# A change to a kernel

A Trainium2 kernel in Tile. Each change is traced through the code before it is run; then its result is given, and at the end why.

## The inputs

From the reference program:

~~~python
D_MODEL = 1024
BATCH = 1
SEQ = 512
DEPTH = 1
HEAD_DIM = 128
HEADS_PER_GROUP = 4
ATTN_GROUPS = ((128, 1), (512, 4), (2048, 16))
N_ATTN_GROUPS = len(ATTN_GROUPS)
ATTN_HEADS = HEADS_PER_GROUP * N_ATTN_GROUPS
ATTN_QK_WIDTH = ATTN_HEADS * HEAD_DIM
ATTN_OUT_WIDTH = HEADS_PER_GROUP * HEAD_DIM
BLOCK = 128
ROPE_THETA = 500000.0
ROPE_DIM = HEAD_DIM // 4
SSM_WIDTH = 512
SSM_GROUP = 16
SSM_GROUPS = SSM_WIDTH // SSM_GROUP
SSM_STATE = 64
DT_MIN = 0.001
DT_MAX = 0.1
D_FF = -(-8 * D_MODEL // (3 * 256)) * 256
PLE_DIM = 256
EPS = 1e-6
IN_WIDTH = 3 * ATTN_QK_WIDTH + SSM_WIDTH + 2 * D_MODEL
kernel_name = "hybrid_dilated_attn_s5_gated_block"
~~~

The reference program's inputs, by name, type and shape:

~~~text
x: float32 [1, 512, 1024]
p: float32 [1, 1, 512, 256]
positions: int32 [1, 512]
g_mix: float32 [1, 1024]
w_in: float32 [1, 1024, 7168]
a_re: float32 [1, 32, 64]
a_im: float32 [1, 32, 64]
log_dt: float32 [1, 32]
b_re: float32 [1, 32, 64, 16]
b_im: float32 [1, 32, 64, 16]
c_re: float32 [1, 32, 16, 64]
c_im: float32 [1, 32, 16, 64]
d_skip: float32 [1, 32, 16]
w_attn_proj: float32 [1, 512, 1024]
w_glu_a: float32 [1, 512, 1024]
w_glu_b: float32 [1, 512, 1024]
w_out: float32 [1, 1024, 1024]
g_ffn: float32 [1, 1024]
w_ffn_gate: float32 [1, 1024, 2816]
w_ffn_up: float32 [1, 1024, 2816]
w_ffn_down: float32 [1, 2816, 1024]
w_ple_gate: float32 [1, 1024, 1024]
w_ple_proj: float32 [1, 256, 1024]
g_final: float32 [1024]
~~~

## The kernel

This version passes the check below. Parts that the changes do not touch are left out, as marked.

~~~python
import math
from contextlib import ExitStack
import numpy as np
import concourse.bass as bass
import concourse.tile as tile
from concourse import mybir
from concourse._compat import with_exitstack
F32 = mybir.dt.float32
F32R = mybir.dt.float32r
I32 = mybir.dt.int32
AF = mybir.ActivationFunctionType
ALU = mybir.AluOpType
AX = mybir.AxisListType
P = 128
T = 512
D = 1024
KD = D // P
NH = 4
NG = 3
HD = 128
QKW = 1536
SSMW = 512
DFF = 2816
PLE = 256
EPS = 1e-6
NEG = -1.0e30
O_U = 3 * QKW
O_GA = O_U + SSMW
O_GS = O_GA + D
SCALE = 1.0 / math.sqrt(HD)
MAGIC = 12582912.0
SLOT = 1024
NG_EARLY = 5
SLACK = 0.8
KINDS = ("scale", "front", "rotary", "first heads", "ssm", "last heads")
C_ID, C_MC, C_MP, C_M1, C_M2, C_E, C_INV, C_SGN, C_N = 0, 128, 256, 384, 512, 640, 656, 657, 658
def make_consts():
# ... lines 38 to 46 left out
    c[:32, C_E:C_E + 16] = np.tile(np.eye(16), (2, 1))
    inv = (500000.0 ** (-np.arange(16) * 2.0 / 32.0)).astype(np.float32)
    c[:, C_INV] = np.tile(inv, 8)
    c[:, C_SGN] = np.tile(np.repeat([-1.0, 1.0], 16), 4)
    return c
def _two_pi_parts():
    rest = 2.0 * math.pi
    parts = []
    for bits in (10, 23):
        q = math.floor(rest * 2.0**bits) / 2.0**bits
        parts.append(q)
        rest -= q
    parts.append(float(np.float32(rest)))
    return parts
TWO_PI = _two_pi_parts()
# ... lines 62 to 67 left out
):
    nc = tc.nc
    ctx.enter_context(tc.manual_schedule())
    pe_now = [0.0]
    ahead_now = [0.0]
    def now():
        return max(pe_now[0], ahead_now[0])
    ready = {}
    def tile_name(ap):
        return getattr(ap, "tensor", ap).name
    def extent(ap):
        t = getattr(ap, "tensor", ap)
        if t is ap or tile_name(ap).startswith(("us", "ks", "ys", "rot", "in_", "out_")):
            return (0, P, 0, 1 << 30)
        pitch = math.prod(t.shape[1:])
        p0, c0 = divmod(ap.offset, pitch)
        return (p0, p0 + ap.ap[0][1], c0, c0 + 1 + sum(abs(s) * (n - 1) for s, n in list(ap.ap)[1:]))
    def mark(ap, at):
        e = extent(ap)
        kept = [r for r in ready.get(tile_name(ap), ())
                if not (e[0] <= r[0][0] and r[0][1] <= e[1] and e[2] <= r[0][2] and r[0][3] <= e[3])]
        ready[tile_name(ap)] = kept + [(e, at)]
    def when(*aps):
        last = 0.0
        for a in aps:
            if hasattr(a, "free_size") and tile_name(a) in ready:
                e = extent(a)
                for r, at in ready[tile_name(a)]:
                    if at > last and r[0] < e[1] and e[0] < r[1] and r[2] < e[3] and e[2] < r[3]:
                        last = at
        return last
    def after(*aps, extra=SLACK):
        return max(0.0, when(*aps) - now() + extra)
    last_read = {}
    def in_psum(ap):
        return tile_name(ap).startswith(("mm", "aux"))
    class Engine:
        def __init__(self, eng, fixed, per, per1):
            self.eng, self.fixed, self.per, self.per1 = eng, fixed, per, per1
            self.free, self.last, self.func = 0.0, 0.0, None
        def __getattr__(self, name):
# ... lines 109 to 111 left out
            def call(dst, *args, **kw):
                per = self.per1 if name in ("tensor_scalar", "tensor_copy", "memset") else self.per
                ins = [a for a in (*args, *kw.values()) if hasattr(a, "free_size")]
                start = max(self.free, pe_now[0], when(*ins),
                            *(last_read.get(tile_name(a), 0.0) for a in ins if in_psum(a)))
                if name == "activation" and args[1] not in (AF.Copy, AF.Square, self.func):
                    self.func = args[1]
                    start += 1.3
                shared = self is pool or self is dve and sum(not in_psum(a) for a in ins) > 1
                cost = self.fixed + per * max(dst.free_size(), ins[0].free_size() if "reduce" in name else 0)
                if shared:
                    other = dve if self is pool else pool
                    if other.free > start:
                        start += 0.4 * other.last
                        if self is dve:
                            other.free += cost
                self.free, self.last = start + cost, cost
                mark(dst, self.free + 0.15)
                for a in ins:
                    if in_psum(a):
                        last_read[tile_name(a)] = self.free + 0.15
                return fn(dst, *args, **kw)
            return call
        def lag(self, extra=0.0):
            return max(0.0, self.free - now() + extra)
    dma_free = [0.0]
    def load(dst, src, eng=nc.sync):
        start = max(dma_free[0], pe_now[0], when(src))
        dma_free[0] = start + max(0.5, src.nbytes() / 3.6e5)
        scattered = tile_name(src).startswith(("us", "ks"))
        mark(dst, dma_free[0] + (6.0 if scattered else 2.0))
        eng.dma_start(dst, src)
    dve = Engine(nc.vector, 0.13, 0.00107, 0.0006)
    pool = Engine(nc.gpsimd, 0.2, 0.0023, 0.0023)
    sca = Engine(nc.scalar, 0.17, 0.00088, 0.00088)
    x, p, w_in = x[0], p[0, 0], w_in[0]
    w_attn_proj, w_glu_a, w_glu_b, w_out = w_attn_proj[0], w_glu_a[0], w_glu_b[0], w_out[0]
    w_ffn_gate, w_ffn_up, w_ffn_down = w_ffn_gate[0], w_ffn_up[0], w_ffn_down[0]
    w_ple_gate, w_ple_proj = w_ple_gate[0], w_ple_proj[0]
    out = out[0]
    x_r = x.rearrange("(i r) d -> r i d", r=4)
    p_r = p.rearrange("(i r) d -> r i d", r=4)
    out_r = out.rearrange("(i r) d -> r i d", r=4)
    cpool = ctx.enter_context(tc.tile_pool(name="cpool", bufs=1))
    wpool = ctx.enter_context(tc.tile_pool(name="wpool", bufs=1))
    psum = ctx.enter_context(tc.tile_pool(name="psum", bufs=1, space=bass.MemoryType.PSUM))
    dram = ctx.enter_context(tc.tile_pool(name="dram", bufs=1, space=bass.MemoryType.DRAM))
    apool = ctx.enter_context(tc.tile_pool(name="apool", bufs=1))
    uid = [0]
    def nm(s):
        uid[0] += 1
        return f"{s}_{uid[0]}"
    banks = {"mm": [], "aux": []}
    bank_free = {}
    def bank(tag):
        name = nm(tag)
        used = banks[tag]
        if len(used) >= 4:
            bank_free[name] = last_read.get(used[-4], 0.0)
        used.append(name)
        return psum.tile([P, 512], F32, tag=tag, name=name, bufs=4)
    def mm_ps():
        return bank("mm")
    def aux_ps():
        return bank("aux")
    def room(n=1):
        used = banks["aux"]
        return max([0.0] + [last_read.get(u, 0.0) - now() for u in used[-4:][:n]])
    chunks = []
    keys = []
    RAW_BUFS, HL_BUFS = 4, 3
    class Weights:
        def __init__(self):
            self.raw = {}
            self.hl = {}
            self.nd = 0
            self.ns = 0
            self.np = 0
        def dma(self):
            i = self.nd
            if i >= len(chunks):
                return
            self.nd += 1
            _, nk, n = chunks[i].shape
            t = wpool.tile([P, SLOT], F32, tag="raw", name=nm("raw"), bufs=RAW_BUFS)
            v = t[:, :nk * n].rearrange("p (k n) -> p k n", n=n)
            load(v, chunks[i])
            self.raw[i] = t
        def split(self):
# ... lines 201 to 209 left out
            hi = wp.tile([P, SLOT], F32R, tag="whi", name=nm("whi"), bufs=4 if end else HL_BUFS)
            lo = wp.tile([P, SLOT], F32R, tag="wlo", name=nm("wlo"), bufs=4 if end else HL_BUFS)
            sca.copy(hi[:, :sz], t[:, :sz])
            def low():
                dve.tensor_sub(lo[:, :sz], t[:, :sz], hi[:, :sz].bitcast(F32))
                while self.nd < min(i + 1 + RAW_BUFS, len(chunks)):
                    self.dma()
            defer(dve, low, hi)
            self.hl[i] = tuple(w[:, :sz].rearrange("p (k n) -> p k n", n=n) for w in (hi, lo))
        def get(self, key, more=1):
            i = self.np
            self.np += 1
            assert keys[i] == key, (keys[i], key)
            self.ahead(more)
            wh, wl = self.hl.pop(i)
            if tile_name(wl) not in ready:
                flush(True)
            return wh, wl
        def ahead(self, n):
            while self.ns < min(self.np + n, len(chunks)):
                self.split()
    ws = Weights()
    def wsrc(w, r0, nk, c0, n):
        return w[r0:r0 + nk * P, c0:c0 + n].rearrange("(k p) n -> p k n", p=P)
    def add(key, w, r0, nk, c0, n):
        keys.append(key)
        chunks.append(wsrc(w, r0, nk, c0, n))
    def add_qk(h):
        for g in range(NG):
            for o in (0, QKW, 2 * QKW)[:2 if g else 3]:
                add("qk", w_in, 0, KD, o + (g * NH + h) * HD, HD)
    def add_v(hp, g):
        for k in range(2):
            add("v", w_in, k * 512, 4, 2 * QKW + g * 512 + hp * 256, 256)
    gate_order = [(key, 2 * mp + j) for mp in range(4) for key in ("ga", "gs") for j in range(2)]
    PLAN = (("v", 0, 1), ("u", 0), ("u", 1), ("u", 2), ("u", 3), ("v2",),
# ... lines 246 to 265 left out
    HF = DFF // 2
    NF = HF // P
# ... lines 268 to 281 left out
    held = []
    def defer(eng, fn, *aps):
        held.append((eng, aps, fn))
    def flush(force=False):
        for item in list(held):
            eng, aps, fn = item
            if force or when(*aps) <= max(now(), eng.free):
                held.remove(item)
                fn()
    bg = []
    def spawn(gen, kind, delay=0.0):
        bg.append([now() + delay, gen, kind])
        bg.sort(key=lambda item: KINDS.index(item[2]))
    def tick(limit=3.0, kinds=KINDS, keys=()):
        flush()
        for item in [item for item in bg if item[2] in kinds]:
            while item[0] <= now() and dve.lag() < limit and sca.lag() < limit:
                if keys and done.issuperset(keys):
                    return
                try:
                    item[0] = next(item[1]) + now()
                except StopIteration:
                    bg.remove(item)
                    break
    done = set()
    def drain(*keys, kinds=KINDS):
        while bg and not (keys and done.issuperset(keys)):
            ahead_now[0] = max(now() + 0.05, min(i[0] for i in bg if i[2] in kinds))
            tick(1e9, kinds, keys)
        ahead_now[0] = 0.0
    def pe_step(ps, cost, *aps):
        pe_now[0] = max(pe_now[0], when(*aps), bank_free.get(tile_name(ps), 0.0)) + cost
        mark(ps, pe_now[0] + 0.13)
    def mmf(ps, lhsT, rhs, start=True, stop=True):
        pe_step(ps, max(0.0017 * rhs.free_size() + 0.01, 0.22), lhsT, rhs)
        nc.tensor.matmul(ps, lhsT=lhsT, rhs=rhs, start=start, stop=stop)
    def transpose(ps, src, n=P):
        pe_step(ps, 0.07, src)
        nc.tensor.transpose(ps, src, ident[:n, :n])
    def mm3(ps, lh, ll, rh, rl, start, stop):
        pe_step(ps, 3 * (0.0135 + 0.000417 * rh.free_size()), lh, ll, rh, rl)
        nc.tensor.matmul(ps, lhsT=lh, rhs=rh, start=start, stop=False)
        nc.tensor.matmul(ps, lhsT=lh, rhs=rl, start=False, stop=False)
        nc.tensor.matmul(ps, lhsT=ll, rhs=rh, start=False, stop=stop)
    def gemm(ps, w, c0, act, start=True, stop=True, k0=0):
        wh, wl = w
        ah, al = act
        nk = wh.shape[1]
        for k in range(nk):
            mm3(ps, wh[:, k, c0:c0 + P], wl[:, k, c0:c0 + P], ah[:, k0 + k, :], al[:, k0 + k, :],
                start and k == 0, stop and k == nk - 1)
            if k == 3:
                ws.ahead(2)
            if k < nk - 1:
                tick()
    cpool.tile([P, 136], F32, name="pad")
    cst = cpool.tile([P, C_N], F32, name="cst")
    ident = cst[:, C_ID:C_ID + P]
    ones = cpool.tile([P, 1], F32, name="ones")
    pool.memset(ones, 1.0)
    halfpi = cpool.tile([P, 1], F32, name="halfpi")
    pool.memset(halfpi, math.pi / 2)
    gmix = cpool.tile([P, KD], F32, name="gmix")
    gffn = cpool.tile([P, KD], F32, name="gffn")
    cosT = cpool.tile([P, T], F32, name="cosT")
    sinT = cpool.tile([P, T], F32, name="sinT")
    warm = psum.tile([P, 512], F32, tag="mm", name="warm", bufs=4)
    rs_res = cpool.tile([P, 4], F32, name="rs_res")
    dve.memset(cosT[:, 0:P], 1.0)
    def keep_warm(n):
        for i in range(n):
            nc.tensor.matmul(warm[:, 0:P], lhsT=cosT[:, 0:P], rhs=cosT[:, 0:P], start=True, stop=True)
    keep_warm(5)
    st = cpool.tile([P, 3, 4], F32, name="xstat")
    st_i = cpool.tile([P, 4], I32, name="xstat_i")
    xn = apool.tile([P, 2, KD, T], F32R, tag="A", name="xn")
    xn_hi, xn_lo = xn[:, 0], xn[:, 1]
    def rsqrt(r, v, t, it, eng=dve):
        dve.tensor_scalar(it, v.bitcast(I32), 1, None, op0=ALU.logical_shift_right)
        dve.tensor_scalar(r.bitcast(I32), it, -1.0, 1597463007.0, op0=ALU.mult, op1=ALU.add)
        for _ in range(3):
            if eng is dve and v.shape[1] == 1:
                eng.scalar_tensor_tensor(t, r, v, r, op0=ALU.mult, op1=ALU.mult)
            else:
                eng.tensor_mul(t, r, r)
                eng.tensor_mul(t, t, v)
            eng.tensor_scalar(t, t, -0.5, 1.5, op0=ALU.mult, op1=ALU.add)
            eng.tensor_mul(r, r, t)
    def blocks(ap):
        return ap.rearrange("p (r b i) -> p b r i", r=4, b=4)
    def inner(ap):
        return ap.rearrange("p (b r i) -> p b r i", r=4, b=4)
    def chunked(ap):
        return ap.rearrange("p (r k a) -> p a r k", r=4, a=2)
    mix = ExitStack()
    L3a = mix.enter_context(tc.tile_pool(name="L3a", bufs=1))
    attnF = L3a.tile([P, NH, T], F32, name="attnF")
    yF = L3a.tile([P, 4, T], F32, name="yF")
    def gate_tile():
        return L3a.tile([P, T], F32, tag="gate", name=nm("gate"), bufs=NG_EARLY)
    ssm = ExitStack()
    SP = ssm.enter_context(tc.tile_pool(name="SP", bufs=1, side="right"))
# ... lines 384 to 389 left out
    din = sb_[0:16, 386:418]
    def reduce_angle(eng, ang, t, n, nh, r):
        eng.tensor_scalar(t, ang, 1.0 / (2 * math.pi), MAGIC, op0=ALU.mult, op1=ALU.add)
        eng.tensor_scalar(n, t, -MAGIC, None, op0=ALU.add)
# ... lines 394 to 398 left out
        for c in TWO_PI:
            for m in (nh, n):
                if eng is pool:
                    eng.tensor_scalar(t, m, -c, None, op0=ALU.mult)
                    eng.tensor_add(r, src, t)
                else:
                    eng.scalar_tensor_tensor(r, m, -c, src, op0=ALU.mult, op1=ALU.add)
                src = r
            yield 0.0
        if eng is pool:
            yield after(r, extra=0.0)
        dve.tensor_scalar(r, r, math.pi, -math.pi, op0=ALU.min, op1=ALU.max)
    rot = dram.tile([2, 16, T], F32, name="rot")
    us = dram.tile([SSMW, 8, 64], F32, name="us")
    kscr = [dram.tile([16, 2, 4, 240], F32, name=f"ks{i}") for i in range(4)]
    yscr = [dram.tile([P, 8, 64], F32, name=f"ys{i}") for i in range(4)]
    u2 = SP.tile([P, 32, 64], F32, name="u2")
    pw = SP.tile([P, 2, 16, 9], F32, name="pw")
    ph = SP.tile([P, 2, 16, 64], F32, name="ph")
    rho = SP.tile([P, 16], F32, name="rho")
    Bb = SP.tile([P, 2, 16, 16], F32, name="Bb")
    bblk = SP.tile([P, 2, 4, 2, 16], F32, name="bblk")
    CT = SP.tile([P, 2, 16, 16], F32, name="CT")
    dT = SP.tile([32, 16], F32, name="dT")
    Hp = SP.tile([P, 2, 4, 2, 64], F32, name="Hp")
    kp = SP.tile([32, 4, P], F32, name="kp")
    pos_i = SP.tile([P, 64], F32, tag="BpT", name="pos").bitcast(I32)
    def sp(shape, tag, bufs=1):
        return SP.tile(shape, F32, tag=tag, name=nm(tag), bufs=bufs)
    def sb(shape, tag, bufs=1):
        return L3b.tile(shape, F32, tag=tag, name=nm(tag), bufs=bufs)
    def rescale():
        for k in range(KD + 2):
            if k < KD:
                dve.tensor_mul(xs[k], xs[k], rs_bc)
            if 1 <= k <= KD:
                sca.copy(xn_hi[:, k - 1], xs[k - 1])
            if k > 1:
                dve.tensor_sub(xn_lo[:, k - 2], xs[k - 2], xn_hi[:, k - 2].bitcast(F32))
            yield 0.0
        done.add("scale")
    def rotary_tables():
        G, V = pool, dve
        w = sp([P, 8, 64], "turn")
        ang, at, an, anh, ar = (w[:, i] for i in range(5))
        G.tensor_copy(ang, pos_i)
        G.tensor_scalar(ang, ang, cst[:, C_INV:C_INV + 1], None, op0=ALU.mult)
        yield from reduce_angle(G, ang, at, an, anh, ar)
        yield after(w, extra=0.0)
        sca.activation(w[:, 7], ar, AF.Sin)
        V.scalar_tensor_tensor(at, ar, -1.0, ar, op0=ALU.mult, op1=ALU.max)
        sca.activation(w[:, 6], at, AF.Sin, scale=-1.0, bias=halfpi)
        for i in range(2):
            load(rot[i].rearrange("f (b c) -> b f c", b=8), w[:, 6 + i])
        wide = sp([P, 2, T], "Bp", 2)
        for i in range(2):
            load(wide[:, i], bass.AP(tensor=rot.tensor, offset=rot.offset + 16 * T * i,
                                     ap=[[0, 8], [T, 16], [1, T]]))
        yield after(wide, extra=0.0)
        c, s = (wide[:, i].rearrange("p (i r) -> p r i", r=4) for i in range(2))
        sca.copy(cosT.rearrange("p (r i) -> p r i", r=4), c)
        sca.activation(sinT.rearrange("p (r i) -> p r i", r=4), s, AF.Copy, scale=cst[:, C_SGN:C_SGN + 1])
        done.add("tables")
    def ssm_prep():
        sc = sp([P, 4, 9, 16], "tb").rearrange("p a b c -> p (a b c)")
# ... lines 464 to 474 left out
        ps = aux_ps()
# ... lines 476 to 479 left out
        def new():
            nxt[0] += 1
            return par[:, nxt[0] - 1, :]
# ... lines 483 to 494 left out
        V = dve
# ... lines 496 to 519 left out
        G = pool
# ... lines 521 to 535 left out
        sn, cs = new(), new()
        sca.activation(sn, rr, AF.Sin, scale=0.5)
        V.scalar_tensor_tensor(t, rr, -1.0, rr, op0=ALU.mult, op1=ALU.max)
        sca.activation(cs, t, AF.Sin, scale=-0.5, bias=halfpi)
# ... lines 540 to 605 left out
    def phases():
        G = pool
# ... lines 608 to 631 left out
    def ssm_inputs(q):
        V = dve
# ... lines 634 to 640 left out
        def tmp():
            return sp([P, 4, 9, 16], "tb")[:, :, 0:8]
# ... lines 643 to 674 left out
    def ssm_outputs(q):
        V = dve
# ... lines 677 to 698 left out
        ps = aux_ps()
# ... lines 700 to 709 left out
        for g2 in range(2):
            load(kscr[q][:, g2, :, 112:240], kp[16 * g2:16 * g2 + 16], nc.scalar)
        if q:
            while ("y", q - 1) not in done:
                yield 0.5
        toep = sp([P, 2, 4, P], "Bp", 2)
        front[q][2] = toep
        yield after(kscr[q], extra=0.0)
        k = kscr[q][:, :, :, :]
        load(toep.rearrange("p a g n -> p (a g) n"),
             bass.AP(tensor=k.tensor, offset=k.offset, ap=[[16, 8], [8 * 240, 16], [240, 8], [1, P]]), nc.scalar)
    def ssm_states(q):
        V = dve
        gs = slice(4 * q, 4 * q + 4)
        w = front[q][0]
        pr, pi = ph[:, 0, gs], ph[:, 1, gs]
        d = sp([P, 2, 4, 64], "turn")
        def tmp():
            return sp([P, 4, 9, 16], "tb").rearrange("p a b c -> p (a b c)")[:, 0:256].rearrange("p (g k) -> p g k", g=4)
        tt = tmp()
        V.tensor_mul(d[:, 0], w[:, 0], pr)
        V.tensor_mul(tt, w[:, 1], pi)
        V.tensor_add(d[:, 0], d[:, 0], tt)
        V.tensor_mul(d[:, 1], w[:, 1], pr)
        V.tensor_mul(tt, w[:, 0], pi)
        V.tensor_sub(d[:, 1], d[:, 1], tt)
        yield 0.0
        for i in range(2):
            for g in range(4):
                V.tensor_tensor_scan(w[:, i, g], rho[:, 4 * q + g:4 * q + g + 1].to_broadcast([P, 64]),
                                     d[:, i, g], 0.0, ALU.mult, ALU.add)
        yield 0.0
        n = slice(0, 63)
        tt = tmp()
        for i, (sa, sb2, op) in enumerate(((0, 1, ALU.subtract), (1, 0, ALU.add))):
            V.tensor_mul(d[:, i], w[:, sa], pr)
            V.tensor_mul(tt, w[:, sb2], pi)
            for g2 in range(2):
                sl = slice(64 * g2, 64 * g2 + 64)
                V.tensor_tensor(Hp[sl, i, :, g2, 1:64], d[sl, i, :, n], tt[sl, :, n], op=op)
        done.add(("states", q))
        yield 0.0
    def ssm_y(q):
        yield after(Hp, front[q][2])
        _, Cp, toep = front[q]
        ps = aux_ps()
        for g in range(4):
            o = ps[:, g * P:(g + 1) * P]
            for i in range(2):
                mmf(o, Cp[:, i, g, 1:9, :].rearrange("p d c -> p (d c)"),
                    Hp[:, i, g].rearrange("p a k -> p (a k)"), i == 0, False)
            for g2 in range(2):
                mmf(o[:, g2 * 64:g2 * 64 + 64], toep[:, g2, g], u2[:, 8 * q + 2 * g + g2, :],
                    False, g2 == 1)
        done.add(("y", q))
        y2 = sp([P, 8, 64], "w", 2)
        sca.activation(y2, ps.rearrange("p (g k) -> p g k", k=64), AF.Gelu_apprx_tanh)
        load(yscr[q], y2, nc.scalar)
    def ssm_store(q):
        yield after(yscr[q], extra=0.0)
        for g in range(8):
            load(yF[16 * g:16 * g + 16, q, :].rearrange("c (s k) -> c s k", s=8),
                 yscr[q].rearrange("(s c) g k -> g c s k", c=16)[g], nc.scalar)
    def together(*gens):
        live = [[now(), g] for g in gens]
        while live:
            for item in list(live):
                if item[0] <= now():
                    try:
                        item[0] = now() + next(item[1])
                    except StopIteration:
                        live.remove(item)
                    yield 0.0
            if live:
                yield max(0.0, min(i[0] for i in live) - now())
    def one_by_one(*gens):
        for gen in gens:
            yield from gen
    def ssm_front():
        yield from ssm_prep()
        done.add("prep")
        yield from phases()
        done.add("phases")
    def ssm_main():
        while "prep" not in done or "u" not in done:
            yield 1.0
        yield from together(ssm_inputs(0), ssm_outputs(0))
        while "phases" not in done:
            yield 1.0
        for q in range(4):
            steps = [one_by_one(ssm_states(q), ssm_y(q), ssm_store(q))]
            if q < 3:
                steps += [ssm_inputs(q + 1), ssm_outputs(q + 1)]
            yield from together(*steps)
        done.add("ssm")
# ... lines 805 to 807 left out
    def attention(h):
        V = dve
# ... lines 810 to 819 left out
        ps = aux_ps()
# ... lines 821 to 840 left out
        yield after(q0, q1, q2, extra=0.0)
# ... lines 842 to 851 left out
        done.add(("scores", h))
        def later(ap):
            return blocks(ap)[:, 1:4]
        prev_r = prev.rearrange("p (b r i) -> p b r i", r=4, b=3)
        def comb(E, dst, op):
            E.tensor_tensor(dst, g1, g2, op=op)
            E.tensor_tensor(dst, dst, cur, op=op)
            E.tensor_tensor(later(dst), later(dst), prev_r, op=op)
# ... lines 860 to 862 left out
        ps = aux_ps()
# ... lines 864 to 873 left out
        yield after(st, extra=0.0)
# ... lines 875 to 877 left out
        yield after(st, extra=0.0)
        sca.activation(st[:, 896:1920], st[:, 896:1920], AF.Exp, scale=SCALE)
        dn = sb([P, T], "mx")
        comb(V, dn, ALU.add)
        while (h // 2, 1) not in vt or 2 not in vt:
            yield 1.0
        v1, v2 = attnF[:, h].rearrange("p (r d) -> p r d", r=4), vt[2]
        yield after(st, v0, v1, v2)
        o = aux_ps()
        for r in range(4):
            sl = slice(r * P, (r + 1) * P)
            mmf(o[:, sl], v1[:, r], g1[:, sl], r == 0, False)
            mmf(o[:, sl], v2[:, r, h * P:(h + 1) * P], g2[:, sl], False, False)
        for b in range(4):
            mmf(blocks(o)[:, b], v0[:, b], blocks(cur)[:, b], False, False)
            if b:
                mmf(blocks(o)[:, b], v0[:, b - 1], prev[:, (b - 1) * P:b * P], False, b == 3)
        sca.copy(attnF[:, h], o)
        yield after(dn, extra=-0.5)
        ps = aux_ps()
        for r in range(4):
            transpose(ps[:, r * P:(r + 1) * P], dn[:, r * P:(r + 1) * P])
        V.reduce_sum(mq, ps.rearrange("p (b c) -> p b c", c=P), axis=AX.X)
        V.reciprocal(mq, mq)
        yield after(mq)
        dps = aux_ps()
        for r in range(4):
            transpose(dps[:, r * P:(r + 1) * P], mq[:, r:r + 1].to_broadcast([P, P]))
        V.tensor_mul(attnF[:, h], attnF[:, h], dps)
        done.add(("attention", h))
    swap16 = [(i + 16) % 32 for i in range(32)]
    def rotate(key, dest, view):
        n = 32 * len(dest)
        while "tables" not in done:
            yield 0.3
        yield after(*(t for t, _ in dest), extra=0.0)
        pk = sb([P, T], "pk")[0:n]
        for j, (t, i) in enumerate(dest):
            sca.copy(pk[32 * j:32 * j + 32], t[0:32, i])
        yield after(pk, extra=0.0)
        sh = sb([P, T], "rsh")[0:n]
        dve.stream_shuffle(sh, pk, swap16)
        if view:
            dve.tensor_mul(inner(pk), inner(pk), blocks(cosT[0:n]))
            dve.tensor_mul(inner(sh), inner(sh), blocks(sinT[0:n]))
        else:
            dve.tensor_mul(pk, pk, cosT[0:n])
            dve.tensor_mul(sh, sh, sinT[0:n])
        dve.tensor_add(pk, pk, sh)
        yield after(pk, extra=0.0)
        for j, (t, i) in enumerate(dest):
            sca.copy(t[0:32, i], pk[32 * j:32 * j + 32])
        done.add(key)
    def do_qk(h):
        dest = []
        for g in range(NG):
            if h and g:
                drain(("scores", h - 1), kinds=("rotary", "first heads", "last heads"))
            t = sb([P, 2, T], "qk", 4)
            for i in range(2 if g else 3):
                ps = mm_ps()
                gemm(ps, get("qk"), 0, (xn_hi, xn_lo))
                out = vT[h] if i == 2 else t[:, i]
                if g == 0:
                    sca.copy(inner(out), blocks(ps))
                else:
                    sca.copy(out, ps)
                if i < 2:
                    dest.append((t, i))
                if (g, i) in ((0, 1), (2, 1)):
                    spawn(rotate(("rot", h, g), dest, g == 0), "rotary")
                    dest = []
                if (g, i) == (0, 1):
                    if h:
                        drain(("values", h - 1), kinds=("rotary", "first heads", "last heads"))
                    vT[h] = sb([P, T], "vT")
                tick()
            qk[h, g] = t
    def v_evac(hp, pv, b):
        sca.copy(attnF[:, 2 * hp:2 * hp + 2, b * P:(b + 2) * P].rearrange("p h (b d) -> p b h d", b=2),
                 pv.rearrange("p (b h d) -> p b h d", b=2, h=2))
    def do_v(hp, g):
        pv = [mm_ps(), mm_ps()]
# ... lines 961 to 978 left out
        pv = [mm_ps() for _ in range(4)]
# ... lines 980 to 995 left out
    L3v = mid.enter_context(tc.tile_pool(name="L3v", bufs=1))
    vt2 = L3v.tile([P, 4, 512], F32, name="vt2")
    xus = ExitStack()
    XU = xus.enter_context(tc.tile_pool(name="XU", bufs=1))
    xu = XU.tile([P, 2, KD, T], F32R, name="xu")
    xu_hi, xu_lo = xu[:, 0], xu[:, 1]
# ... lines 1002 to 1016 left out
    nc.sync.dma_start(pos_i, bass.AP(tensor=ps_.tensor, offset=ps_.offset, ap=[[64, 8], [0, 16], [1, 64]]))
# ... lines 1018 to 1028 left out
    tp, tm, nt = {}, {}, [0]
    def turn(r, hb):
        ps = aux_ps()
        for kk in range(4):
            k = hb * 4 + kk
            transpose(ps[:, kk * P:(kk + 1) * P], xts[r][:, k * P:(k + 1) * P])
        tp[r, hb] = ps.rearrange("p (k t) -> p k t", t=P)
    def half(r, hb):
        return slice(None), slice(hb * 4, hb * 4 + 4), slice(r * P, (r + 1) * P)
    def scaled(r, hb):
        g = gmix[:, hb * 4:hb * 4 + 4].unsqueeze(2).to_broadcast([P, 4, P])
        tm[r, hb] = vt2[:, nt[0] % 3].rearrange("p (k t) -> p k t", t=P)
        nt[0] += 1
        dve.tensor_tensor(tm[r, hb], tp[r, hb], g, op=ALU.mult)
    due = {}
    def high(r, hb):
        sca.copy(xu_hi[half(r, hb)], tm[r, hb])
        due[r, hb, 0] = due[r, hb, 1] = sca.free + 0.15
    def low(r, hb):
        dve.tensor_sub(xu_lo[half(r, hb)], tm[r, hb], xu_hi[half(r, hb)].bitcast(F32))
        due[r, hb, 2] = dve.free + 0.15
    def square(r):
        sca.activation(xts[r], xts[r], AF.Square, accum_out=st[:, 0, r:r + 1])
    wv0 = []
    def product(r, kh, part):
        first = r % 2 == 0 and kh == 0 and part == 0
        if first:
            pv0.append(mm_ps())
        o = pv0[r // 2][:, (r % 2) * 256:(r % 2) * 256 + 256]
        sl = slice(r * P, (r + 1) * P)
        a, w = ((xu_hi, 0), (xu_hi, 1), (xu_lo, 0))[part]
        for k in range(4 * kh, 4 * kh + 4):
            pe_now[0] = max(pe_now[0], due[r, kh, part])
            pe_step(o, 0.12, wv0[kh][w])
            nc.tensor.matmul(o, lhsT=a[:, k, sl], rhs=wv0[kh][w][:, k % 4],
                             start=first and k == 0,
                             stop=r % 2 == 1 and kh == 1 and part == 2 and k == KD - 1)
    def weights(n):
        ws.ahead(n)
    ps = mm_ps()
    transpose(ps[:, 0:KD], grow, KD)
    dve.tensor_copy(gmix, ps[:, 0:KD])
    keep_warm(5)
    turn(0, 0)
    turn(0, 1)
    scaled(0, 0)
    scaled(0, 1)
    high(0, 0)
    wv0.append(get("v", 0))
    high(0, 1)
    keep_warm(6)
    low(0, 0)
    flush(True)
    low(0, 1)
    product(0, 0, 0)
    ws.ahead(1)
    turn(1, 0)
    turn(1, 1)
    scaled(1, 0)
    scaled(1, 1)
# ... lines 1089 to 1094 left out
    low(1, 0)
    wv0.append(get("v", 0))
    low(1, 1)
    product(0, 1, 0)
# ... lines 1099 to 1111 left out
    product(1, 1, 2)
    turn(3, 0)
    turn(3, 1)
    scaled(3, 0)
    high(3, 0)
# ... lines 1117 to 1124 left out
    for r in (2, 3):
        for part in range(3):
            product(r, 0, part)
        if r == 2:
            for part in range(3):
                product(r, 1, part)
        else:
            product(3, 1, 0)
            product(3, 1, 1)
    square(2)
    square(3)
    dve.tensor_scalar(st[:, 1], st[:, 0], 1.0 / D, EPS, op0=ALU.mult, op1=ALU.add)
    rsqrt(rs_res, st[:, 1], st[:, 2], st_i)
    product(3, 1, 2)
    xs = [t[:, i] for t, i in ((yF, 0), (yF, 1), (yF, 2), (yF, 3), (vt2, 3), (vt2, 0), (attnF, 2), (attnF, 3))]
    for k in range(KD):
        pool.tensor_add(xs[k], xu_hi[:, k].bitcast(F32), xu_lo[:, k].bitcast(F32))
    spawn(ssm_main(), "ssm")
    spawn(ssm_front(), "front")
    spawn(rotary_tables(), "rotary")
    pu = [mm_ps(), mm_ps()]
    gemm(pu[0], get("u"), 0, (xu_hi, xu_lo))
    ps = aux_ps()
    for r in range(4):
        transpose(ps[:, r * P:(r + 1) * P], rs_res[:, r:r + 1].to_broadcast([P, P]))
    rs_bc = sp([P, 2, 4, 9, 16], "Cp", 2).rearrange("p i g d c -> p (i g d c)")[:, 0:T]
    sca.copy(rs_bc, ps)
    spawn(rescale(), "scale")
    for b in range(4):
        sca.activation(attnF[:, 0:2, b * P:(b + 1) * P],
                       pv0[b // 2][:, (b % 2) * 256:(b % 2) * 256 + 256].rearrange("p (h d) -> p h d", h=2),
                       AF.Copy, scale=rs_res[:, b:b + 1])
    vt[0, 1] = True
    gemm(pu[1], get("u"), 0, (xu_hi, xu_lo))
    def do_u(m):
        if m < 2:
            ps = pu[m]
        else:
            ps = mm_ps()
            gemm(ps, get("u"), 0, (xu_hi, xu_lo))
        usb = sp([P, 8, 64], "w", 2)
        dve.tensor_mul(usb.rearrange("p (a r) k -> p a r k", a=2), chunked(ps), chunked(rs_bc))
        load(us[m * P:(m + 1) * P], usb)
        if m == 3:
            done.add("u")
        tick()
    gate_t = {}
    late = []
    def do_gates(a, b):
        for key, m in gate_order[a:b]:
            ps = mm_ps()
            gemm(ps, get(key), 0, (xn_hi, xn_lo))
            t = late[0]() if late else gate_tile()
            sca.activation(t, ps, AF.Sigmoid)
            gate_t[key, m] = t
            tick()
    def split_act(src, dst):
        for k in range(4):
            yield after(src[:, k], extra=0.0)
            sca.copy(dst[:, 0, k], src[:, k])
            yield after(dst[:, 0, k], extra=0.0)
            dve.tensor_sub(dst[:, 1, k], src[:, k], dst[:, 0, k].bitcast(F32))
    for step in PLAN[1:]:
# ... lines 1188 to 1191 left out
        elif step[0] == "v2":
            do_v2()
            xus.close()
            L3b = mid.enter_context(tc.tile_pool(name="L3b", bufs=1))
# ... lines 1196 to 1200 left out
        else:
            if step[1] == 3:
                drain("prep")
            if step[1] == NG_EARLY:
# ... lines 1205 to 1207 left out
                R = again.enter_context(tc.tile_pool(name="R", bufs=1, side="right"))
                xr = R.tile([P, 4, D], F32, name="xr")
                load(xr, x_r.rearrange("r i d -> i r d"))
                mg = ExitStack()
                GL = mg.enter_context(tc.tile_pool(name="GL", bufs=1, side="right"))
                late.append(lambda: GL.tile([P, T], F32, tag="gate", name=nm("gate"), bufs=16 - NG_EARLY))
                yt = GL.tile([P, 2, 4, T], F32R, name="yt")
                GL.tile([P, 120], F32, name="pad_gl")
                spawn(split_act(yF, yt), "rotary")
            if step[2] == 16:
                drain()
                mid.close()
                M = mg.enter_context(tc.tile_pool(name="M", bufs=1))
                at = M.tile([P, 2, 4, T], F32R, name="at")
# ... lines 1222 to 1224 left out
    mT = apool.tile([P, 2, KD, T], F32R, tag="A", name="mT")
    flush(True)
    for mp in range(4):
# ... lines 1228 to 1237 left out
        for j in range(2):
            m = 2 * mp + j
            gemm(pc[j], wga, j * P, (yt[:, 0], yt[:, 1]))
            t1 = M.tile([P, T], F32, tag="t1", name=nm("t1"), bufs=2)
            dve.tensor_mul(t1, pa[j], gate_t["ga", m])
            t2 = M.tile([P, T], F32, tag="t2", name=nm("t2"), bufs=2)
            sca.activation(t2, pb[j], AF.Sigmoid)
            dve.tensor_mul(t2, pc[j], t2)
            t3 = M.tile([P, T], F32, tag="t3", name=nm("t3"), bufs=1)
# ... lines 1247 to 1253 left out
    L4 = ctx.enter_context(tc.tile_pool(name="L4", bufs=1))
    rs2 = L4.tile([P, T], F32, name="rs2")
    ssq = L4.tile([P, T], F32, name="ssq")
    h1g = L4.tile([P, 2, KD, T], F32R, tag="B", name="h1g")
    h1T = L4.tile([P, KD, T], F32, name="h1T")
    gfin = L4.tile([P, D], F32, name="gfin")
    pool.dma_start(gfin, g_final.partition_broadcast(P))
    pT = L4.tile([P, 2, 2, T], F32R, name="pT")
    pts = []
    for r in range(4):
        pt = L4.tile([P, PLE], F32, tag="pt", name=nm("pt"), bufs=4)
        pool.dma_start(pt, p_r[r])
        pts.append(pt)
    for m in range(KD):
        ps = aux_ps()
# ... lines 1269 to 1271 left out
        ps = mm_ps()
# ... lines 1273 to 1279 left out
        else:
            sq = L4.tile([P, T], F32, tag="sq", name=nm("sq"), bufs=2)
# ... lines 1282 to 1284 left out
    st2 = L4.tile([P, 3, 4], F32, name="st2")
    st2_i = L4.tile([P, 4], I32, name="st2_i")
    def rms2_a():
        ps = aux_ps()
        for b in range(4):
            mmf(ps[:, b:b + 1], ssq[:, b * P:(b + 1) * P], ones[:, 0:1])
        dve.tensor_scalar(st2[:, 0], ps[:, 0:4], 1.0 / D, EPS, op0=ALU.mult, op1=ALU.add)
        rsqrt(st2[:, 1], st2[:, 0], st2[:, 2], st2_i)
    def rms2_b():
        ps = aux_ps()
        for b in range(4):
            transpose(ps[:, b * P:(b + 1) * P], st2[:, 1, b:b + 1].to_broadcast([P, P]))
        sca.copy(rs2, ps)
    fp = ExitStack()
    R2 = fp.enter_context(tc.tile_pool(name="R2", bufs=1, side="right"))
    act = R2.tile([P, 2, NF, T], F32R, name="act")
    R2.tile([P, 120], F32, name="pad_r2")
    h2 = apool.tile([P, 2, KD, T], F32R, tag="A", name="h2")
    late = None
    for hf in range(2):
        for f in range(NF):
# ... lines 1306 to 1313 left out
            tg = R2.tile([P, T], F32, tag="tg", name=nm("tg"), bufs=2)
            tu = R2.tile([P, T], F32, tag="tu", name=nm("tu"), bufs=2)
# ... lines 1316 to 1330 left out
        if hf == 1:
            late = L4.tile([P, 2, 4, D], F32, tag="B", name="late")
            h3, proj = late[:, 0], late[:, 1]
            for c in range(2):
                wph, wpl = get("pp")
                cs = slice(512 * c, 512 * c + 512)
                for r in range(4):
                    sl = slice(r * P, (r + 1) * P)
                    ps = aux_ps()
                    for k in range(2):
                        mm3(ps, pT[:, 0, k, sl], pT[:, 1, k, sl], wph[:, k, :], wpl[:, k, :], k == 0, k == 1)
                    sca.copy(proj[:, r, cs], ps)
        for m in range(KD):
            ps = mm_ps()
            gemm(ps, get("dn"), 0, (act[:, 0], act[:, 1]), stop=False)
            gemm(ps, get("dn"), 0, (act[:, 0], act[:, 1]), start=False, k0=6)
            dve.tensor_add(h1T[:, m], h1T[:, m], ps)
            if hf == 1:
                sca.copy(h2[:, 0, m], h1T[:, m])
                dve.tensor_sub(h2[:, 1, m], h1T[:, m], h2[:, 0, m].bitcast(F32))
    fp.close()
    L6 = ctx.enter_context(tc.tile_pool(name="L6", bufs=1))
    L6.tile([P, 192], F32, name="pad6")
    ssf = L6.tile([P, 4, 4], F32, name="ssf")
    fst = L6.tile([P, 4, 4], F32, name="fst")
    fst_i = L6.tile([P, 4], I32, name="fst_i")
    sq_ = L6.tile([P, 1], F32, name="sq_")
    def finish(c0, n, r, pv, pt_, last=False):
        cs = slice(c0, c0 + n)
        part = ssf[:, r, parts[r]:parts[r] + 1]
        parts[r] += 1
        sg = L6.tile([P, 512], F32, tag="sg", name=nm("sg"), bufs=3)[:, 0:n]
        sca.activation(sg, pv, AF.Sigmoid)
        dve.tensor_mul(sg, sg, proj[:, r, cs])
        dve.tensor_add(h3[:, r, cs], sg, pt_)
        jk = L6.tile([P, 512], F32, tag="jk", name=nm("jk"), bufs=2)[:, 0:n]
        if c0 + n == D and last:
            sca.activation(sq_[:, 0:1], ones, AF.Sqrt)
            dve.scalar_tensor_tensor(jk, h3[:, r, cs], 1.0, h3[:, r, cs], op0=ALU.mult, op1=ALU.mult, accum_out=part)
        else:
            sca.activation(jk, h3[:, r, cs], AF.Square, accum_out=part)
        if not last:
            pool.tensor_mul(h3[:, r, cs], h3[:, r, cs], gfin[:, cs])
        return part
    def gate_part(ps, r, kh, w, cols, start, stop):
        sl = slice(r * P, (r + 1) * P)
        for kk in range(2):
            k = 2 * kh + kk
            mm3(ps, h2[:, 0, k, sl], h2[:, 1, k, sl], w[0][:, kk, cols], w[1][:, kk, cols],
                start and kk == 0, stop and kk == 1)
            flush()
    def back(ps, k0, n, r):
        for k in range(n):
            transpose(ps[:, k * P:(k + 1) * P], h1T[:, k0 + k, r * P:(r + 1) * P])
    parts = [0, 0, 0, 0]
    every = slice(0, 512)
    pv = [mm_ps() for _ in range(4)]
    ph_ = [aux_ps() for _ in range(4)]
    for kh in range(4):
        w = get("pg")
        for r in range(4):
            gate_part(pv[r], r, kh, w, every, kh == 0, kh == 3)
            if kh == 1:
                back(ph_[r], 0, 4, r)
            if r == 1:
                ws.ahead(min(kh + 2, 4))
            if kh == 3:
                finish(0, 512, r, pv[r], ph_[r])
    def root2(r):
        ss, v, rs, t1 = (fst[:, i, r:r + 1] for i in range(4))
        sca.activation(t1, v, AF.Sqrt)
        dve.tensor_scalar(ss, v, -0.5, None, op0=ALU.mult)
        dve.reciprocal(rs, t1)
        dve.tensor_scalar(t1, rs, rs, ss, op0=ALU.mult, op1=ALU.mult)
        dve.tensor_scalar(rs, t1, 1.5, rs, op0=ALU.add, op1=ALU.mult)
        return rs
    def rsqrt1(r):
        _, v, rs, t1 = (fst[:, i, r:r + 1] for i in range(4))
        it = fst_i[:, r:r + 1]
        dve.tensor_scalar(it, v.bitcast(I32), 1, None, op0=ALU.logical_shift_right)
        dve.tensor_scalar(rs.bitcast(I32), it, -1.0, 1597463007.0, op0=ALU.mult, op1=ALU.add)
        dve.tensor_scalar(v, v, -0.5, None, op0=ALU.mult)
        for _ in range(3):
            dve.tensor_scalar(t1, rs, rs, v, op0=ALU.mult, op1=ALU.mult)
            dve.tensor_scalar(rs, t1, 1.5, rs, op0=ALU.add, op1=ALU.mult)
        return rs
    def mean(r, part):
        dve.tensor_scalar(fst[:, 1, r:r + 1], part, 1.0 / D, fst[:, 0, r:r + 1], op0=ALU.mult, op1=ALU.add)
    def write_out(r, part):
        mean(r, part)
        rs = rsqrt1(r)
        sca.activation(h3[:, r, 0:512], h3[:, r, 0:512], AF.Copy, scale=rs)
        load(out_r[r][:, 0:512], h3[:, r, 0:512])
        dve.tensor_scalar(h3[:, r, 512:D], h3[:, r, 512:D], rs, None, op0=ALU.mult)
        load(out_r[r][:, 512:D], h3[:, r, 512:D])
    wl = []
    before = None
    for r in range(4):
        for c0, n in ((512, 512),) if r < 3 else ((512, 256), (768, 256)):
            pt_ = aux_ps()[:, 0:n]
            back(pt_, c0 // P, n // P, r)
            ps = mm_ps()[:, 0:n]
            for kh in range(4):
                if len(wl) <= kh:
                    wl.append(get("pg"))
                gate_part(ps, r, kh, wl[kh], slice(c0 - 512, c0 - 512 + n), kh == 0, kh == 3)
            if c0 + n == D:
                ss = fst[:, 0, r:r + 1]
                dve.reduce_sum(ss, ssf[:, r, 0:parts[r]], axis=AX.X)
                dve.tensor_scalar(ss, ss, 1.0 / D, EPS, op0=ALU.mult, op1=ALU.add)
            part = finish(c0, n, r, ps, pt_, r == 3)
            if before:
                write_out(*before)
            before = (r, part) if c0 + n == D else None
    mean(*before)
    rs = root2(3)
    sca.activation(h3[:, 3, 0:512], h3[:, 3, 0:512], AF.Copy, scale=rs)
    load(out_r[3][:, 0:512], h3[:, 3, 0:512], nc.scalar)
    dve.scalar_tensor_tensor(h3[:, 3, 512:D], h3[:, 3, 512:D], rs, gfin[:, 512:D], op0=ALU.mult, op1=ALU.mult)
    load(out_r[3][:, 512:D], h3[:, 3, 512:D])
_INS = ["x", "p", "positions", "g_mix", "w_in", "a_re", "a_im", "log_dt", "b_re", "b_im", "c_re", "c_im",
        "d_skip", "w_attn_proj", "w_glu_a", "w_glu_b", "w_out", "g_ffn", "w_ffn_gate", "w_ffn_up",
        "w_ffn_down", "w_ple_gate", "w_ple_proj", "g_final"]
_OUTS = [((1, 512, 1024), "float32")]
def kernel(**inputs):
    import numpy as _np
    import concourse.bacc as _bacc
    import concourse.tile as _tile
    from concourse import mybir as _mybir
    from concourse.bass_utils import run_bass_kernel_spmd as _run
    nc = _bacc.Bacc("TRN2", target_bir_lowering=False, num_devices=1)
    arrays, args = {}, []
    data = {name: _np.ascontiguousarray(inputs[name]) for name in _INS}
    data["consts"] = make_consts()
    for name, a in data.items():
        arrays[f"in_{name}_dram"] = a
        args.append(nc.dram_tensor(f"in_{name}_dram", a.shape, _mybir.dt.from_np(a.dtype), kind="ExternalInput").ap())
    for i, (shape, dtype) in enumerate(_OUTS):
        dt = _mybir.dt.from_np(_np.dtype(dtype))
        args.append(nc.dram_tensor(f"out_{i}_dram", shape, dt, kind="ExternalOutput").ap())
# ... lines 1471 to 1476 left out
~~~

## The check

Each version is built for the chip and then run in the instruction-level simulator with its race detector on. The run must end, and the outputs must be finite and agree with the reference within bounds. A version can fail by a data race, a semaphore race, a deadlock, NaN or inf, wrong values, a read of memory that it has not written, or a refusal by the build. The simulator fills memory that was never written with NaN and refuses most reads of bytes that still belong to an earlier tile. Tile gives a tile its slot at its first write; tiles of one tag take their slots in the order in which the code first writes them, while other ready work may be reordered; a deadlock over slots is found when the kernel is built. The race detector takes semaphore waits and drains, with what follows from them, as order. Queue order serves between TensorE's matmuls and transposes, except in the row-tile case below; on another engine it does not order a compute instruction's write after an earlier compute instruction's read, whatever the distance. It also counts as data races, when nothing orders them, two engines on one PSUM bank and 32-partition quadrant, reads included; two matmuls from different row tiles of one tiling mode into one bank and quadrant; and two Pool instructions in which different Q7 cores both read or both write the same 16 partitions, the cores being counted from each operand's start partition. A wait on an engine's compute instruction covers its earlier compute instructions. Most reads of SBUF or PSUM bytes last written under another tensor's name are refused, padding included.

## Change 1, to the kernel above

~~~diff
--- before.py
+++ after.py
@@ -140,6 +140,8 @@
         dma_free[0] = start + max(0.5, src.nbytes() / 3.6e5)
         scattered = tile_name(src).startswith(("us", "ks"))
         mark(dst, dma_free[0] + (6.0 if scattered else 2.0))
+        if eng is nc.scalar:
+            sca.free = max(sca.free, pe_now[0]) + 0.4
         eng.dma_start(dst, src)
     dve = Engine(nc.vector, 0.13, 0.00107, 0.0006)
     pool = Engine(nc.gpsimd, 0.2, 0.0023, 0.0023)
@@ -428,8 +430,10 @@
     def sb(shape, tag, bufs=1):
         return L3b.tile(shape, F32, tag=tag, name=nm(tag), bufs=bufs)
     def rescale():
+        xs = [t[:, i] for t, n in ((yF, 4), (vt2, 4)) for i in range(n)]
         for k in range(KD + 2):
             if k < KD:
+                dve.tensor_add(xs[k], xu_hi[:, k].bitcast(F32), xu_lo[:, k].bitcast(F32))
                 dve.tensor_mul(xs[k], xs[k], rs_bc)
             if 1 <= k <= KD:
                 sca.copy(xn_hi[:, k - 1], xs[k - 1])
@@ -717,7 +721,7 @@
         yield after(kscr[q], extra=0.0)
         k = kscr[q][:, :, :, :]
         load(toep.rearrange("p a g n -> p (a g) n"),
-             bass.AP(tensor=k.tensor, offset=k.offset, ap=[[16, 8], [8 * 240, 16], [240, 8], [1, P]]), nc.scalar)
+             bass.AP(tensor=k.tensor, offset=k.offset, ap=[[16, 8], [8 * 240, 16], [240, 8], [1, P]]))
     def ssm_states(q):
         V = dve
         gs = slice(4 * q, 4 * q + 4)
@@ -769,7 +773,7 @@
         yield after(yscr[q], extra=0.0)
         for g in range(8):
             load(yF[16 * g:16 * g + 16, q, :].rearrange("c (s k) -> c s k", s=8),
-                 yscr[q].rearrange("(s c) g k -> g c s k", c=16)[g], nc.scalar)
+                 yscr[q].rearrange("(s c) g k -> g c s k", c=16)[g])
     def together(*gens):
         live = [[now(), g] for g in gens]
         while live:
@@ -1065,11 +1069,10 @@
                              stop=r % 2 == 1 and kh == 1 and part == 2 and k == KD - 1)
     def weights(n):
         ws.ahead(n)
+    turn(0, 0)
     ps = mm_ps()
     transpose(ps[:, 0:KD], grow, KD)
     dve.tensor_copy(gmix, ps[:, 0:KD])
-    keep_warm(5)
-    turn(0, 0)
     turn(0, 1)
     scaled(0, 0)
     scaled(0, 1)
@@ -1136,9 +1139,6 @@
     dve.tensor_scalar(st[:, 1], st[:, 0], 1.0 / D, EPS, op0=ALU.mult, op1=ALU.add)
     rsqrt(rs_res, st[:, 1], st[:, 2], st_i)
     product(3, 1, 2)
-    xs = [t[:, i] for t, i in ((yF, 0), (yF, 1), (yF, 2), (yF, 3), (vt2, 3), (vt2, 0), (attnF, 2), (attnF, 3))]
-    for k in range(KD):
-        pool.tensor_add(xs[k], xu_hi[:, k].bitcast(F32), xu_lo[:, k].bitcast(F32))
     spawn(ssm_main(), "ssm")
     spawn(ssm_front(), "front")
     spawn(rotary_tables(), "rotary")
@@ -1354,23 +1354,26 @@
     ssf = L6.tile([P, 4, 4], F32, name="ssf")
     fst = L6.tile([P, 4, 4], F32, name="fst")
     fst_i = L6.tile([P, 4], I32, name="fst_i")
-    sq_ = L6.tile([P, 1], F32, name="sq_")
-    def finish(c0, n, r, pv, pt_, last=False):
+    root_ = L6.tile([P, 1], F32, name="root_")
+    def finish(c0, n, r, pv, pt_, between=None):
         cs = slice(c0, c0 + n)
         part = ssf[:, r, parts[r]:parts[r] + 1]
         parts[r] += 1
-        sg = L6.tile([P, 512], F32, tag="sg", name=nm("sg"), bufs=3)[:, 0:n]
+        h = h3[:, r, cs]
+        sg = L6.tile([P, 512], F32, tag="sg", name=nm("sg"), bufs=4)[:, 0:n]
         sca.activation(sg, pv, AF.Sigmoid)
         dve.tensor_mul(sg, sg, proj[:, r, cs])
-        dve.tensor_add(h3[:, r, cs], sg, pt_)
+        dve.tensor_add(h, sg, pt_)
+        if between:
+            between()
         jk = L6.tile([P, 512], F32, tag="jk", name=nm("jk"), bufs=2)[:, 0:n]
-        if c0 + n == D and last:
-            sca.activation(sq_[:, 0:1], ones, AF.Sqrt)
-            dve.scalar_tensor_tensor(jk, h3[:, r, cs], 1.0, h3[:, r, cs], op0=ALU.mult, op1=ALU.mult, accum_out=part)
+        if c0 == 768:
+            sca.activation(root_, ones, AF.Sqrt)
+            dve.scalar_tensor_tensor(jk, h, 1.0, h, op0=ALU.mult, op1=ALU.mult, accum_out=part)
         else:
-            sca.activation(jk, h3[:, r, cs], AF.Square, accum_out=part)
-        if not last:
-            pool.tensor_mul(h3[:, r, cs], h3[:, r, cs], gfin[:, cs])
+            sca.activation(jk, h, AF.Square, accum_out=part)
+        if r < 2 or not c0:
+            pool.tensor_mul(h, h, gfin[:, cs])
         return part
     def gate_part(ps, r, kh, w, cols, start, stop):
         sl = slice(r * P, (r + 1) * P)
@@ -1396,14 +1399,8 @@
                 ws.ahead(min(kh + 2, 4))
             if kh == 3:
                 finish(0, 512, r, pv[r], ph_[r])
-    def root2(r):
-        ss, v, rs, t1 = (fst[:, i, r:r + 1] for i in range(4))
-        sca.activation(t1, v, AF.Sqrt)
-        dve.tensor_scalar(ss, v, -0.5, None, op0=ALU.mult)
-        dve.reciprocal(rs, t1)
-        dve.tensor_scalar(t1, rs, rs, ss, op0=ALU.mult, op1=ALU.mult)
-        dve.tensor_scalar(rs, t1, 1.5, rs, op0=ALU.add, op1=ALU.mult)
-        return rs
+    def mean(r, part):
+        dve.tensor_scalar(fst[:, 1, r:r + 1], part, 1.0 / D, fst[:, 0, r:r + 1], op0=ALU.mult, op1=ALU.add)
     def rsqrt1(r):
         _, v, rs, t1 = (fst[:, i, r:r + 1] for i in range(4))
         it = fst_i[:, r:r + 1]
@@ -1413,18 +1410,30 @@
         for _ in range(3):
             dve.tensor_scalar(t1, rs, rs, v, op0=ALU.mult, op1=ALU.mult)
             dve.tensor_scalar(rs, t1, 1.5, rs, op0=ALU.add, op1=ALU.mult)
-        return rs
-    def mean(r, part):
-        dve.tensor_scalar(fst[:, 1, r:r + 1], part, 1.0 / D, fst[:, 0, r:r + 1], op0=ALU.mult, op1=ALU.add)
-    def write_out(r, part):
-        mean(r, part)
-        rs = rsqrt1(r)
-        sca.activation(h3[:, r, 0:512], h3[:, r, 0:512], AF.Copy, scale=rs)
-        load(out_r[r][:, 0:512], h3[:, r, 0:512])
-        dve.tensor_scalar(h3[:, r, 512:D], h3[:, r, 512:D], rs, None, op0=ALU.mult)
+    def root2(r, meanwhile):
+        ss, v, rs, t1 = (fst[:, i, r:r + 1] for i in range(4))
+        sca.activation(t1, v, AF.Sqrt)
+        meanwhile()
+        dve.tensor_scalar(ss, v, -0.5, None, op0=ALU.mult)
+        dve.reciprocal(rs, t1)
+        dve.tensor_scalar(t1, rs, rs, ss, op0=ALU.mult, op1=ALU.mult)
+        dve.tensor_scalar(rs, t1, 1.5, rs, op0=ALU.add, op1=ALU.mult)
+    def rs_of(r):
+        return fst[:, 2, r:r + 1]
+    def low_half(r):
+        sca.activation(h3[:, r, 0:512], h3[:, r, 0:512], AF.Copy, scale=rs_of(r))
+        load(out_r[r][:, 0:512], h3[:, r, 0:512], nc.scalar if r == 3 else nc.sync)
+    def high_half(r):
+        if r < 2:
+            dve.tensor_scalar(h3[:, r, 512:D], h3[:, r, 512:D], rs_of(r), None, op0=ALU.mult)
+        else:
+            dve.scalar_tensor_tensor(h3[:, r, 512:D], h3[:, r, 512:D], rs_of(r), gfin[:, 512:D],
+                                     op0=ALU.mult, op1=ALU.mult)
         load(out_r[r][:, 512:D], h3[:, r, 512:D])
+    def write_out(r):
+        low_half(r)
+        high_half(r)
     wl = []
-    before = None
     for r in range(4):
         for c0, n in ((512, 512),) if r < 3 else ((512, 256), (768, 256)):
             pt_ = aux_ps()[:, 0:n]
@@ -1438,16 +1447,20 @@
                 ss = fst[:, 0, r:r + 1]
                 dve.reduce_sum(ss, ssf[:, r, 0:parts[r]], axis=AX.X)
                 dve.tensor_scalar(ss, ss, 1.0 / D, EPS, op0=ALU.mult, op1=ALU.add)
-            part = finish(c0, n, r, ps, pt_, r == 3)
-            if before:
-                write_out(*before)
-            before = (r, part) if c0 + n == D else None
-    mean(*before)
-    rs = root2(3)
-    sca.activation(h3[:, 3, 0:512], h3[:, 3, 0:512], AF.Copy, scale=rs)
-    load(out_r[3][:, 0:512], h3[:, 3, 0:512], nc.scalar)
-    dve.scalar_tensor_tensor(h3[:, 3, 512:D], h3[:, 3, 512:D], rs, gfin[:, 512:D], op0=ALU.mult, op1=ALU.mult)
-    load(out_r[3][:, 512:D], h3[:, 3, 512:D])
+            part = finish(c0, n, r, ps, pt_, (lambda r=r: write_out(r - 1)) if 0 < r < 3 else None)
+            if r < 2:
+                mean(r, part)
+                rsqrt1(r)
+            elif r == 2:
+                part2 = part
+            elif c0 == 512:
+                mean(2, part2)
+                rsqrt1(2)
+    mean(3, part)
+    low_half(2)
+    root2(3, lambda: high_half(2))
+    low_half(3)
+    high_half(3)
 _INS = ["x", "p", "positions", "g_mix", "w_in", "a_re", "a_im", "log_dt", "b_re", "b_im", "c_re", "c_im",
         "d_skip", "w_attn_proj", "w_glu_a", "w_glu_b", "w_out", "g_ffn", "w_ffn_gate", "w_ffn_up",
         "w_ffn_down", "w_ple_gate", "w_ple_proj", "g_final"]
~~~

### Trace

1. Hunks in order.
   - `load` gains a model-only update of `sca.free`.
   - `rescale` builds its own `xs` from `yF` 0..3 and `vt2` 0..3, and gains a DVE add of `xu_hi` and `xu_lo`. The Pool adds and the outer `xs` go.
   - The `toep` and `yF` loads move from the scalar queue to the sync queue.
   - `turn(0, 0)` moves ahead of the `gmix` transpose, and one `keep_warm(5)` goes.
   - The tail: `sq_` becomes `root_`, `sg` goes from 3 to 4 bufs, `finish` takes `between`, and the rms, scale and store steps are split into `mean`, `rsqrt1`, `root2`, `low_half`, `high_half`, `write_out`.

2. `sca.free = max(sca.free, pe_now[0]) + 0.4`. `sca` is bound after `def load`, but the name is looked up at call time, and every call comes after `sca = Engine(...)`. No instruction is added. The value feeds `lag`, `when` and `tick`, so the interleaving of the generators can shift. Could a shift reverse a slot order? `toep` is gated by `while ("y", q - 1) not in done`, `ssm_main` waits for "prep", "u" and "phases", and matmuls wait in program order. Rotary's `w` and ssm's `d` share tag "turn" with one buffer. `rotary_tables` is spawned early and ranks ahead of "ssm" in `KINDS`, while `ssm_states` must wait for `done.add("phases")`. The parts of `phases` and `ssm_inputs` that might use the tags are left out, so a small risk stays.

3. `rescale`: is `xs` complete and alive? k=0: `dve.tensor_add(yF[:,0], xu_hi[:,0], xu_lo[:,0])`, then the multiply by `rs_bc`. k=1: `yF[:,1]`, and `sca.copy(xn_hi[:,0], xs[0])`. k=4: `vt2[:,0]`. k=7: `vt2[:,3]`. k=8: copy of `xs[7]` and sub of `xs[6]`. k=9: sub of `xs[7]`. Every slice is written by the add before the multiply reads it, in shape [128, 512], F32 by bitcast, all SBUF at partition 0. The two inputs start in one quadrant, so the VectorE hang condition on quadrants that the Trainium skill gives is not met.

4. Does anything else still hold `vt2` 0..2? `scaled` puts `tm` there through `nt[0] % 3`, and `high` and `low` read it; all are issued before the spawn, and Tile tracks the overwrite. Earlier reads of `yF` are tracked by Tile in the same way. `attnF` 2 and 3 are simply no longer used as scratch, and `v_evac` writes them on its own. No other printed line uses the removed outer `xs`.

5. Now the sharper question: `xu` belongs to `XU`, closed by `xus.close()` after `do_v2()`, and `rescale` is lazy. If an add were issued after the close, it would use a tile of a closed pool. Also `do_v2` fills `vt2`, where now four slices rest instead of two.
   - The old form already needed `xs[4]` and `xs[5]` in `vt2` (slices 3 and 0) consumed before `do_v2` overwrote them, so steps k up to 7 had to be issued by then.
   - The new form needs the adds through k=7 before the close, and the subs through k=9 before the evacuation of `vt2`.
   - The drain, if there is one, lies in the omitted parts of `do_v2` or of the PLAN loop.

6. Estimating that window without the omitted lines: "scale" stands first in `KINDS`, and each `gemm` calls `tick()` seven times. A `mm3` costs 3*(0.0135+0.2135), about 0.68, so a gemm of 8 k takes about 5.4 µs. From the spawn, `pu[1]`, u2 and u3 give about 16 µs, and `do_v2` has four banks of matmuls before its evacuation. `rescale` needs on DVE three passes of about 0.68 over 8 blocks, about 16 µs, ahead of the other kinds. That fits before the end of `do_v2` even with no drain. The point stays open only by what is not shown.

7. `toep` and `yF` loads on sync. `kscr` is written by loads on scalar, and `toep` now reads it from sync. Two DMAs are not ordered by a shared queue according to the Trainium skill's DMA page, so the earlier version needed the completion wait just as much, and Tile tracks the `kscr` tensor through `tensor=k.tensor`. Can the sync queue block in a circle? A waiting `toep` load needs its `kscr` stores and the earlier "Bp" users, and `yF` needs the `yscr` store; all are issued earlier in program order. A weight load behind them only waits longer. The destinations and access patterns are unchanged, and neither load casts, so HWDGE serves.

8. Start-up. `turn(0, 0)` takes an "aux" bank, the `gmix` transpose an "mm" bank; the order within each tag is unchanged. The "mm" order is `warm`, `gmix` ps, two for `pv0`, then `pu[0]`. `keep_warm(6)` still comes before `pu[0]` is written, so `warm` is releasable. `turn` needs `xts[0]` and `ident`, not `gmix`; `scaled(0, 0)` still follows `dve.tensor_copy(gmix, ...)`. Closed.

9. Tail, r=0: `ss` is reduced over `parts[0]` = 1 column, then `finish` computes `h`, Square into `part`, and Pool multiplies `h` by `gfin` after the Square. Then `mean(0)`, `rsqrt1(0)` leave rs in `fst[:, 2, 0]`, which is `rs_of(0)`. r=1: `between` runs `write_out(0)`: both halves already carry `gfin`, so the plain scale is right. r=2: `write_out(1)`, Pool skipped for c0=512, `part2` kept. r=3, c0=512: `between` is None; then `mean(2, part2)`, `rsqrt1(2)`. c0=768: `ss` sums `parts[3]` = 2 columns, and the third is `part`.

10. After the loop: `mean(3, part)`, `low_half(2)` (low half has `gfin` from c0=0), `root2(3, ...)` with `high_half(2)` inside multiplying by rs and `gfin`, then both halves of row 3, whose upper half Pool skipped for c0=512 and 768. So `gfin` enters once in each of the eight halves and each is stored once. `root2` reuses `ss` only after `mean(3)` read it; `high_half(2)` touches column 2, not 3. Sqrt's last table use follows the last Sigmoid; later activations are Copy, which is in every set.

11. Operands and space. `root_` as a whole tile is like `ones` in the same call. `sg` adds 2 KiB. Without any `whi`/`wlo` pairs L6 is then about 13 KiB, in room freed by `R2`, whose `act` alone is 45,056 bytes, with `tg` and `tu` 8 KiB more. Even four extra `whi`/`wlo` pairs at 32 KiB stay below that, so the growth fits.

12. Weighing: the tail closes arithmetically, and the queue moves and the start-up close too. The riskiest new access is the lazy read of `xu_hi` and `xu_lo` in `rescale`; `def rescale` as first in `KINDS`, with the old `vt2` scratch already needing those steps early, closes it as far as printed lines go. The lesser risk is a slot order shifted by the timing model. The forecast is a pass.

Verdict before the run: it passes the check (chance of passing: 81 in 100).

### Result

The version deadlocked.

~~~text
DeadlockException: Deadlock detected!
Tile pk_118_1185 (needed by I-1186, InstTensorCopy from kernel.py::133) is waiting for a slot of tag 'pk' of pool 'L3b' (bufs=1); all of that tag's slots are held by pk_107_1122.
Tile raw_127_1234 (needed by I-1235, InstDMACopy from kernel.py::145) is waiting for a slot of tag 'raw' of pool 'wpool' (bufs=4); all of that tag's slots are held by raw_104_1064, raw_112_1140, raw_117_1177, raw_99_1019.
If the tiles on a line above must be live at the same time, raise bufs= for their tag or give some of them another tag.
  line 1484, in kernel: with _tile.TileContext(nc) as tc:
~~~

## Trying a fix

The first line says `pk_118_1185` cannot be written by I-1186 while `pk_107_1122` holds the one "pk" slot. In `rotate`, `pk` lives across two `yield after(pk, extra=0.0)`, and its last readers are the copies back into `t[0:32, i]`. Nothing stops a second `rotate` from starting in between. Its first copy is then issued before the older tile's last reads, so the slot never frees. The second line, `raw_127_1234` behind four held `raw` tiles, likely follows from the stalled ScalarE stream. The trigger is modelled time: `sca.free = max(sca.free, pe_now[0]) + 0.4` and the new DVE add in `rescale` both shift it. A repair can let one rotation finish before the next; a lock does so without SBUF space. The "turn" and "Bp" tiles of `rotary_tables` lack a similar gate before `ssm_states`.

~~~diff
--- before.py
+++ after.py
@@ -799,5 +799,5 @@
             yield 1.0
         yield from together(ssm_inputs(0), ssm_outputs(0))
-        while "phases" not in done:
+        while "phases" not in done or "tables" not in done:
             yield 1.0
         for q in range(4):
@@ -911,4 +911,5 @@
         done.add(("attention", h))
     swap16 = [(i + 16) % 32 for i in range(32)]
+    rotating = []
     def rotate(key, dest, view):
         n = 32 * len(dest)
@@ -916,4 +917,7 @@
             yield 0.3
         yield after(*(t for t, _ in dest), extra=0.0)
+        while rotating:
+            yield 0.3
+        rotating.append(key)
         pk = sb([P, T], "pk")[0:n]
         for j, (t, i) in enumerate(dest):
@@ -932,4 +936,5 @@
         for j, (t, i) in enumerate(dest):
             sca.copy(t[0:32, i], pk[32 * j:32 * j + 32])
+        rotating.remove(key)
         done.add(key)
     def do_qk(h):
~~~

With `rotating` held from the first write of `pk` to its last read, "pk" and "rsh" tiles cannot overlap, and a waiting generator holds no slot of either tag. The holder waits for nothing that the waiter supplies, so every `drain` still ends. No space is added. The risk is that the shifted model times expose another unguarded tag in `attention` or in the left-out ssm lines, or that the deadlock hid the late reads of `xu`. A pass is likelier than not. Chance of passing: 77 in 100.

The patched version passed the check.

The run shows that the lock and the wait for "tables" together, with the rest of the change kept, remove the deadlock; the patched version was not run on a chip. The lock forbids exactly the order that the message reports, and it gives up no overlap of `pk` tiles, since one slot never allowed any. The added wait for "tables" was not tested alone, is not proven needed, and leaves the first `toep` ungated: `ssm_outputs(0)` runs before it. That the `raw` wait followed was a guess resting partly on left-out lines.

## Why change 1 failed

The deciding rule is that under `tc.manual_schedule()` a one-slot tag needs the last read of one tile issued before the first write of the next when both stand on one engine. The kernel enters `tc.manual_schedule()`, so ScalarE issues its instructions in the order written, and `rotate` puts both on it: its last reads and its first write of `pk` are each a `sca.copy`. A second rotation's copy issued first waits for a slot that only copies behind it can free.

Before the change the same `rotate` had no lock; only its timing kept two rotations apart. Which edit tipped the modelled clock, and which two keys met, is not printed.

On a chip. The build stops while the instructions are being ordered, so no program exists and nothing reaches a chip.

The trace in hindsight. Step 2 went wrong. It asked the right question, "Could a shift reverse a slot order?", but tested only `toep` and the tag "turn", and left "a small risk" to omitted lines. No step visited `rotate`, which is printed whole. Its `pk` takes the default `bufs=1` of `sb`, and its only wait on `done` is the one for "tables", which does not keep two rotations apart; `do_qk` spawns two of them per head.

Step 6 held what may be the other half: `rescale` now makes three DVE passes of eight, about 16 µs, ahead of the other kinds. One pass, 8 × 0.678, about 5.4 µs, is new on DVE, and it was used only to judge the lifetimes of `xu` and of the scratch in `vt2`. Its effect on when "tables" is set and when rotations resume was not followed. Step 12 then ranked the `xu` read as the riskiest place and called "a slot order shifted by the timing model", which is the fault that the message reports, the lesser risk. The patched version passed with the `xu` reads as the change left them.

To carry over. When an edit moves the modelled clock that interleaves generators, check each generator that keeps a tile live across a yield, and count how many instances can hold the tag at once. If that can exceed `bufs` under `tc.manual_schedule()`, a lock, another gate or more slots may be needed: a first write that waits for a slot deadlocks when the use that would free the slot stands behind it on the same engine.
